# A change to a kernel

A Trainium2 kernel in raw Bass. Each change is traced through the code before it is run; then its result is given, and at the end why.

## The inputs

From the reference program:

~~~python
D_MODEL = 1024
BATCH = 1
SEQ = 256
DEPTH = 1
CHUNK = 64
Q_BLOCK = 128
SSM_WIDTH = D_MODEL // 2
SSM_GROUP = 16
SSM_GROUPS = SSM_WIDTH // SSM_GROUP
SSM_STATE = 64
ATT_HEADS = 4
ATT_SUB_DIM = 64
ATT_V_DIM = 2 * ATT_SUB_DIM
ATT_QK_WIDTH = ATT_HEADS * 2 * ATT_SUB_DIM
ATT_V_WIDTH = ATT_HEADS * ATT_V_DIM
IN_WIDTH = SSM_WIDTH + 2 * ATT_QK_WIDTH + ATT_V_WIDTH + 2 * D_MODEL
N_EXPERTS = 32
TOP_K = 4
D_EXPERT = D_MODEL
SWIGLU_ALPHA = 1.702
SWIGLU_LIMIT = 7.0
MOE_BLOCK = 256
RMS_EPS = 1e-6
kernel_name = "hybrid_s5_diffattn_moe_block"
~~~

The reference program's inputs, by name, type and shape:

~~~text
x: float32 [1, 256, 1024]
norm1_g: float32 [1, 1024]
w_in: float32 [1, 1024, 4096]
b_gate: float32 [1, 2048]
ssm_a_re: float32 [1, 32, 64]
ssm_a_im: float32 [1, 32, 64]
ssm_log_dt: float32 [1, 32]
ssm_b_re: float32 [1, 32, 64, 16]
ssm_b_im: float32 [1, 32, 64, 16]
ssm_c_re: float32 [1, 32, 16, 64]
ssm_c_im: float32 [1, 32, 16, 64]
ssm_d: float32 [1, 512]
ssm_w_glu: float32 [1, 512, 512]
ssm_b_glu: float32 [1, 512]
q_norm_g: float32 [1, 64]
k_norm_g: float32 [1, 64]
lambda_q1: float32 [1, 64]
lambda_k1: float32 [1, 64]
lambda_q2: float32 [1, 64]
lambda_k2: float32 [1, 64]
subln_g: float32 [1, 128]
w_proj_ssm: float32 [1, 512, 1024]
w_proj_att: float32 [1, 512, 1024]
w_out: float32 [1, 1024, 1024]
norm2_g: float32 [1, 1024]
w_router: float32 [1, 1024, 32]
b_router: float32 [1, 32]
w_up: float32 [1, 32, 1024, 2048]
b_up: float32 [1, 32, 2048]
w_down: float32 [1, 32, 1024, 1024]
b_down: float32 [1, 32, 1024]
~~~

## The kernel

This version passes the check below. Parts that the changes do not touch are left out, as marked.

~~~python
import math
from contextlib import ExitStack
import concourse.bass as bass
from concourse import mybir
ALU = mybir.AluOpType
ACT = mybir.ActivationFunctionType
F32 = mybir.dt.float32
I32 = mybir.dt.int32
U32 = mybir.dt.uint32
AX = mybir.AxisListType.X
P = 128
D = 1024
TOK = 256
TT = TOK // P
KT = D // P
G, PS, H = 32, 64, 16
GG = G // 2
S = G * H
L = P // H
NC = TOK // L
HEADS, SUB = 4, 64
AW = HEADS * 2 * SUB
WIN = S + 3 * AW + 2 * D
CHUNK = 64
E, TOPK = 32, 4
SLOTS = 64
EXTRA = TOK * TOPK // (SLOTS + 1)
TURN = E // 2
ALPHA, LIMIT, EPS = 1.702, 7.0, 1e-6
LAMBDA_INIT = 0.8 - 0.6 * math.exp(0.0)
BIG = 1e30
ROUND = 1.5 * 2.0 ** 23
TWO_PI_1 = 6.28125
TWO_PI_2 = 0.0019350051879882812
TWO_PI_3 = 2 * math.pi - TWO_PI_1 - TWO_PI_2
PIECE = 256
PIECES = 25
LC = 3 * E
RING = 3
SEMS = """diag scale_ps ident a_in c_in b_in vec_in d_in lam_in dve_step pool_step x_sq x_var x_rs xn xT_ps xT dt aT_in
 aT_ps cT_ps trig sincos win_t cp_ready u_sb dram_out u_back q_sq v_sb qk_var qk_rs qk_tm wT_ps wT_sb
 kk_ps kk_sb kk_d m_zero m_in cp_zero U_ps U_sb st_ps st_sb sT_ps s_prev y_ps y_sb yT_ps gelu_sq
 gelu_w gelu_s yT glu_ps glu_s yg gate_sb qkT_ps qkT kz_fill score smax prob lam_e lam_n wt w_ps
# ... lines 44 to 50 stand in the diff
        KB = 256
        arena = ctx.enter_context(nc.sbuf_tensor("arena", [P, 207 * KB], F32))
        u_dram = nc.dram_tensor("u_scratch", (TOK, S), F32, kind="Internal").ap()
        table_dram = nc.dram_tensor("table_scratch", (P, 3), I32, kind="Internal").ap()
        def at(kb, *dims):
            n = 1
            for d in dims:
                n *= d
            o = int(kb * KB)
            v = arena[:, o:o + n]
            names = "abcd"[:len(dims)]
            if len(dims) > 1:
                v = v.rearrange(f"p ({' '.join(names)}) -> p {' '.join(names)}",
                                **{k: d for k, d in zip(names, dims)})
            return v
        UT, DT = KT // 2, KT // 4
        SHARED = UT - 2
        ORDER = (SHARED, *range(SHARED), SHARED + 1)
        ORDER_0 = (0, 2, 1, 3)
        ORDER_LAST = (*range(SHARED, UT), *range(SHARED))
        up_w = [[at(16 * j, 2, 2, D) for j in range(UT)] for _ in range(2)]
        up_w[1][SHARED:] = [at(kb, 2, 2, D) for kb in (104, 160)]
        dn_w = [[at(kb, 4, D) for kb in (64, 80)], [at(kb, 4, D) for kb in (176, 120)]]
        CW = 9 * H
        CR = at(0, GG, 2, CW)
# ... lines 76 to 87 left out
        wg = at(68, 4, 4, P)
# ... lines 89 to 130 left out
        iota = at(201.5, 5 * SLOTS)
# ... lines 132 to 153 left out
        lamv = sm(33, 8)
        subg = sm(41, 1)
        qg = sm(42, 1)
        kg = sm(43, 1)
        dts = sm(44, 2)
        pa = sm(48, 4, GG)
        tr = sm(112, 6, GG)
        mg = sm(208, 2, GG)
        qv = sm(240, 2, TT, 8)
        smx = sm(272, 2, 2)
        nmx = sm(276, 2, 2)
        rsum = sm(280, 2, 2)
        rinv = sm(284, 2, 2)
        warm = sm(288, 1)
        hv = sm(454, TT)
        hrs = sm(456, TT)
        g2 = sm(458, KT)
        g2_rows = sm(466, KT)
        xs_right = sm(474, 1)
        e8r, e8i = sm(290, GG), sm(306, GG)
        cfr, cfi = sm(322, GG), sm(338, GG)
        t16 = [sm(354 + 16 * i, GG) for i in range(6)]
        natA = at(158, 4, P)
        lamrow = at(198, 4, SUB)
# ... lines 178 to 185 stand in the diff
        lin_t = at(138, 4 * P)
# ... lines 187 to 193 stand in the diff
        selg = at(197.5, TT, SLOTS)
        R1 = at(192, TT * E)
        wr = at(193, KT, LC)
        brb = at(196, E)
        one_k = at(196.25, TT, E, TOPK)
        gw_k = at(148, TT, E, TOPK)
        lg = at(202.75, TT, E)
        top_v = at(203, TT, 8)
        top_w = at(203.25, TT, 8)
        gw = at(203.5, TT, 2, E)
        rank = at(149, TT, E)
        cnt = at(204, E)
        ovf = at(204.125, E)
        ovt = at(204.25, E)
        cum = at(204.375, E)
        before = at(204.5, E)
        tabf = at(204.625, 16)
        gwT = at(148, TOK)
        h_junk = at(198, 512)
        iota_e = at(197.25, E)
        xrow = at(198, 4 * P)
        table_row = at(150, 3 * P).bitcast(I32)
        top_i = at(203.375, TT * 8).bitcast(U32).rearrange("p (t n) -> p t n", t=TT)
        table_i = at(203.4375, 4).bitcast(I32)
        B = [ctx.enter_context(nc.psum_tensor(f"bank{i}", [P, 512], F32)) for i in range(8)]
# ... lines 219 to 222 left out
        up_in = [[ctx.enter_context(nc.semaphore(f"up{i}_in")) for i in range(UT)]] * 2
        up_in[1] = up_in[0][:SHARED] + [ctx.enter_context(nc.semaphore(f"up{i}_in_odd")) for i in range(SHARED, UT)]
        dn_in = [[ctx.enter_context(nc.semaphore(f"dn{i}_in_{parity}")) for i in range(DT)]
                 for parity in ("even", "odd")]
# ... lines 227 to 259 left out
        w_up, w_dn, b_up = a["w_up"][0], a["w_down"][0], a["b_up"][0]
# ... lines 261 to 265 left out
        def _(sp):
            def load_up_tile(b, e, parity, j):
                sp.dma_start(up_w[parity][j],
                             w_up[bass.ds(e, 1), 2 * P * j:2 * P * (j + 1), :]
                             .rearrange("o (p r) (h n) -> p (o r) h n", r=2, h=2)).then_inc(up_in[parity][j], 16)
            def load_dn(b, e, parity, j):
                sp.dma_start(dn_w[parity][j],
                             w_dn[bass.ds(e, 1), 4 * P * j:4 * P * (j + 1), :]
                             .rearrange("o (p r) n -> p (o r) n", p=P)).then_inc(dn_in[parity][j], 16)
            for t in range(TT):
                sp.dma_start(hx[:, t, :], a["x"][0, P * t:P * t + P, :]).then_inc(x_in[t], 16)
            for dst, src in piece(0):
                sp.dma_start(dst, src).then_inc(slot_in[0], 16)
# ... lines 279 to 285 left out
            for i in (*range(21), PIECES - 1, *range(21, PIECES - 1)):
# ... lines 287 to 299 left out
                if i > 0:
                    for dst, src in piece(i):
                        sp.dma_start(dst, src).then_inc(arrived, 16)
# ... lines 303 to 310 left out
                        sp.dma_start(lamrow[:, n, :], a[name][0:1, :].to_broadcast([P, SUB]))\
                          .then_inc(s["lam_in"], 16)
                if i == 4:
                    skip = a["ssm_d"][0:1, :].rearrange("o (i q n) -> o q i n", i=4, q=4)
                    for q in range(4):
                        sp.dma_start(dB[32 * q:32 * q + 32].rearrange("p i t h -> p i (t h)"),
                                     skip[:, q].to_broadcast([32, 4, 2 * H])).then_inc(s["d_in"], 16)
                if i == 5:
                    sp.dma_start(bgate, a["b_gate"][0].rearrange("(n p) -> p n", p=P),
                                 allow_slow_non_contiguous=True).then_inc(s["vec_in"], 16)
                    sp.dma_start(subg, a["subln_g"][0].rearrange("(p o) -> p o", o=1)).then_inc(s["vec_in"], 16)
                if i == 6:
                    for t in range(4):
                        sp.dma_start(bglu[32 * t:32 * t + 32],
                                     a["ssm_b_glu"][0][P * t:P * t + P].rearrange("(q r) -> r q", q=4),
                                     allow_slow_non_contiguous=True).then_inc(s["vec_in"], 16)
                if i == 7:
                    for t in range(2):
                        for dst, name in ((qg, "q_norm_g"), (kg, "k_norm_g")):
                            sp.dma_start(dst[64 * t:64 * t + 64], a[name][0].rearrange("(p o) -> p o", o=1))\
                              .then_inc(s["vec_in"], 16)
                if i == 16:
                    sp.wait_ge(s["y_ps"], 1)
                    sp.wait_ge(s["yT_ps"], 2)
                for k in ups_after.get(i, ()):
# ... lines 336 to 342 stand in the diff
            for q in range(4):
                sp.dma_start(bup[E * q:E * q + E], b_up[:, 512 * q:512 * q + 512]).then_inc(bup_in, 16)
# ... lines 345 to 350 stand in the diff
                    load_up_tile(b, e, parity, k)
            def load_ahead(b, e, parity):
                sp.wait_ge(s["up_used"], UT * b - UT)
                for k in range(SHARED, UT):
                    load_up_tile(b, e, parity, k)
            def load_downs(b, e, parity):
                for j in range(DT):
                    sp.wait_ge(s["dn_used"], DT * b - 2 * DT + j + 1)
# ... lines 359 to 371 stand in the diff
                    load_up_tile(1, 1, 1, j)
# ... lines 373 to 382 stand in the diff
                load_ahead(b + 1, after, 1)
                load_downs(b + 1, after, 1)
                load_up(b + 1, after_up, 1)
                load_ahead(b + 2, later, 0)
                load_downs(b + 2, later, 0)
            load_up(TURN, expert_of(TURN), 0)
            load_ahead(TURN + 1, expert_of(TURN + 1), 1)
            with sp.Fori(TURN + 1, last_b, 2) as b:
                this, after, later = expert_of(b), expert_of(b + 1), expert_of(b + 2)
                after_up = expert_of(b + 1)
                load_up(b, this, 1)
                load_downs(b, this, 1)
                load_ahead(b + 1, after, 0)
                load_up(b + 1, after_up, 0)
                load_downs(b + 1, after, 0)
                load_ahead(b + 2, later, 1)
            last = expert_of(last_b)
            sp.wait_ge(s["up_used"], UT * last_b - UT + ORDER_LAST.index(0) + 1)
            load_up_tile(last_b, last, 1, 0)
            sp.wait_ge(s["up_used"], UT * last_b - UT + ORDER_LAST.index(1) + 1)
            for r, arrived in enumerate((s["up_tail"], up_in[1][1])):
                sp.dma_start(up_w[1][1][:, r], w_up[bass.ds(last, 1), 2 * P:4 * P, :]
                             .rearrange("o (p r) (h n) -> r p (o h) n", r=2, h=2)[r]).then_inc(arrived, 16)
            sp.wait_ge(s["dn_used"], DT * last_b - 2 * DT + 1)
            load_dn(last_b, last, 1, 0)
            sp.wait_ge(s["dn_used"], DT * last_b - 2 * DT + 2)
            for half, arrived in enumerate((s["dn_tail"], dn_in[1][1])):
# ... lines 410 to 418 left out
        def _(pool):
# ... lines 420 to 424 left out
            pool.memset(warm, 0.0).then_inc(s["warm"], 1)
            pool.wait_ge(s["warm"], 1)
# ... lines 427 to 447 left out
            pool.iota(iota, pattern=[[1, 5 * SLOTS]], base=1, channel_multiplier=0,
# ... lines 449 to 491 left out
            pool.wait_ge(s["lg_ps"], 2)
            for n in range(2):
                pool.dma_start(bdn[E * n:E * n + E, :], a["b_down"][0][:, 512 * n:512 * n + 512]).then_inc(s["bd_in"], 16)
            pool.memset(iota[:, 4 * SLOTS:], 4.0 * TOK).then_inc(s["loop_z"], 1)
# ... lines 496 to 501 left out
        def _(pe):
# ... lines 503 to 507 left out
            def transposes(jobs):
                for dst, src in jobs:
                    last = pe.transpose(dst, src, ident[0:src.shape[0], 0:src.shape[0]])
# ... lines 511 to 543 left out
            for i in range(2, 8):
                if i == 4:
                    pe.wait_ge(s["cT"], 1)
                for t in range(TT):
                    z_piece(i, xnT, 2 * (i // 2) + t, t)
            def gate_tile(n):
# ... lines 550 to 558 left out
                last.then_inc(s["gate_ps"] if n % 2 == 0 else piece_used, 1)
# ... lines 560 to 664 left out
            def glu():
                pe.wait_ge(s["wg"], 1)
                pe.wait_ge(s["yT"], 2)
                for q2 in range(4):
                    for q in range(4):
                        last = pe.matmul(B[q2 // 2][:, TOK * (q2 % 2):TOK * (q2 % 2) + TOK],
                                         wg[:, q, q2, :],
# ... lines 672 to 697 left out
            for n in range(KT):
# ... lines 699 to 702 left out
                if n == 4:
                    pe.wait_ge(s["o_read"], 2)
# ... lines 705 to 727 left out
            def up_bias(b, banks=(0, 1)):
                pe.wait_ge(bup_in, 64)
                pe.wait_ge(s["bsel"], b + 1)
                for n in banks:
                    for h in range(2):
                        rows = slice(E * (2 * h + n), E * (2 * h + n) + E)
                        last = pe.matmul(B[n][64 * h:64 * h + 64, :], bsel[rows, :], bup[rows, :],
# ... lines 735 to 750 left out
            def logits(t, half):
# ... lines 752 to 758 left out
                if half == 1:
                    last.then_inc(s["lg_ps"], 1)
            def ranks(t):
                o = B[6]
                pe.wait_ge(s["routed"], t + 1)
# ... lines 764 to 775 left out
            for t in range(TT):
                for i in range(21, PIECES):
                    piece_arrived(i)
                    c = i - 21
                    if t == 1 and c >= 2:
                        for half in range(2):
# ... lines 782 to 787 left out
                            if c == 3:
                                last.then_inc(s["out_ps"], 1)
# ... lines 790 to 799 left out
                    if c % 2 == 1:
                        last.then_inc(s["out_ps"], 1)
# ... lines 802 to 807 left out
            def gather_first(t, columns=range(2)):
                pe.wait_ge(s["sel"], t + 1)
                for j in columns:
# ... lines 811 to 814 left out
                    if t == TT - 1:
                        last.then_inc(s["first_rows"], 1)
            def turn_first(j):
                pe.wait_ge(s["row_right"] if j else s["row_left"], 1)
# ... lines 819 to 836 left out
                last.then_inc(s["xr_ps"], 1)
            def turn_rows(nth):
                pe.wait_ge(s["xrow"], nth - 1)
                transposes([(B[2][:, P * j:P * j + P], xrow[:, P * j:P * j + P]) for j in range(4)])\
                    .then_inc(s["xg_ps"], 1)
            def scatter(tokens=range(TT), turned=swT, last=False):
                for t in tokens:
                    for n in range(2):
                        r = slice(64 * n, 64 * n + 64)
                        product = pe.matmul(B[4 + 2 * t + n][:, :], turned[r, t, :], y_s[r, :], start=False,
                                            stop=last, skip_group_check=True)
                        if last:
                            product.then_inc(s["summed"], 1)
            def turn_selection(b):
                pe.wait_ge(s["dsel"], b + 1)
                transposes([(B[3][:, P * t:P * t + P], selw[:, t, :]) for t in range(TT)])\
                    .then_inc(s["swt_ps"], 1)
            def turn_weights():
                pe.wait_ge(s["gw"], 1)
                transposes([(B[3][0:2 * E, P * t:P * t + P], gw[:, t].rearrange("p n e -> p (n e)")) for t in range(TT)]).then_inc(s["gT_ps"], 1)
            def weighted_biases():
                pe.wait_ge(s["gT"], 1)
                pe.wait_ge(s["bd_in"], 32)
                for t in range(TT):
                    for n in range(2):
# ... lines 862 to 868 stand in the diff
                    if first and j == 1:
                        pe.wait_ge(s["xg"], 2)
# ... lines 871 to 881 stand in the diff
                    for r, n in (by_bank if j == order[-1] else by_row):
                        if last_block and j == order[-1] and (r, n) == (1, 0):
# ... lines 884 to 890 stand in the diff
                            last.then_inc(s["row_used"], 1)
                        if j == order[-1] and (r, n) == (1, 0):
                            last.then_inc(s["up_half"], 1)
                    last.then_inc(s["up_used"], 1)
                    if last_block and j == order[1]:
                        pe.wait_ge(s["ysb"], b)
                        turn_selection(b)
                    if first and j == ORDER_0[1]:
                        turn_weights()
                if first:
                    pe.wait_ge(s["gT"], 1)
                elif last_block:
                    scatter(tokens=(0,))
                else:
                    pe.wait_ge(s["ysb"], b)
                    scatter()
                if not last_block:
                    turn_selection(b)
                    gather(b + 2)
                pe.wait_ge(s["act"], b + 1)
                pe.wait_ge(s["swT"], b + 1)
                transposes([(B[3][:, P * j:P * j + P], act_s[:, P * j:P * j + P]) for j in range(4)])\
                    .then_inc(s["aT2_ps"], 1)
                if last_block:
                    scatter(tokens=(1,))
                if not last_block:
                    pe.wait_ge(s["glu_sb"], 2 * b + 2)
                    up_bias(b + 1)
                    turn_rows(b + 2)
                pe.wait_ge(s["aT2"], b + 1)
                for k in range(KT):
                    if last_block and k == KT - 4:
                        pe.wait_ge(s["dn_tail"], 16)
                    elif k % 4 == 0 or (last_block and k == KT - 2):
                        pe.wait_ge(dn_in[parity][k // 4], 8 * b + (8 if parity else 16))
                    for n in range(2):
                        last = pe.matmul(B[3][64 * n:64 * n + 64, :], actT[:, k % 4, k // 4, :],
                                         dn_w[parity][k // 4][:, k % 4, 512 * n:512 * n + 512],
                                         start=(k == 0), stop=(k == KT - 1), skip_group_check=True)
                    if k % 4 == 3:
                        last.then_inc(s["dn_used"], 1)
                if first:
                    weighted_biases()
            gather_first(1)
            counts()
            turn_first(0)
            turn_first(1)
            expert_block(0, 0, first=True)
# ... lines 939 to 945 stand in the diff
            expert_block(last_b - 1, 0, next_to_last=True)
            expert_block(last_b, 1, last_block=True)
            pe.wait_ge(s["ysb"], fourth_last + 4)
            scatter(turned=swT_last, last=True)
        @block.scalar
        def _(act):
            act.dma_start(g1, a["norm1_g"][0].rearrange("(k p) -> p k", p=P),
                          allow_slow_non_contiguous=True).then_inc(s["g1_in"], 16)
            act.wait_ge(s["warm"], 1)
            act.activation(warm, warm, ACT.Sqrt)
            for t in range(TT):
                act.wait_ge(x_in[t], 16)
                act.activation(x_junk[:, t, :], hx[:, t, :], ACT.Square, accum_out=xs[:, t:t + 1])\
                    .then_inc(s["x_sq"], 1)
                act.wait_ge(s["x_var"], t + 1)
                act.activation(xr[:, t:t + 1], xs[:, t:t + 1], ACT.Sqrt).then_inc(s["x_rs"], 1)
            act.wait_ge(s["a_in"], 48)
            act.activation(dts[0:GG], dts[0:GG], ACT.Exp).then_inc(s["dt"], 1)
            b_raw = [(dst, src[0].rearrange("(g t) p h -> (t p) g h", t=2))
                     for dst, src in ((br_raw, a["ssm_b_re"]), (bi_raw, a["ssm_b_im"]))]
            act.dma_start(b_raw[0][0], b_raw[0][1]).then_inc(s["b_in"], 16)
            act.wait_ge(s["scale_ps"], 1)
            act.activation(x_scale, B[7][:, 0:TOK], ACT.Copy).then_inc(s["x_rs"], 1)
            act.wait_ge(s["trig"], 1)
# ... lines 970 to 974 left out
            for t in range(TT):
                act.wait_ge(piece_used, 2)
                act.activation(u_tm[:, t, :], B[t][:, :], ACT.Copy, scale=xr[:, t:t + 1]).then_inc(s["u_sb"], 1)
            act.wait_ge(s["lam_e"], 1)
            act.activation(lamv[:, 0:2], lamv[:, 2:4], ACT.Exp).then_inc(s["lam_n"], 1)
            for n, dst in enumerate((q_tm, k_tm)):
                act.wait_ge(piece_used, 4 + 2 * n)
                for t in range(TT):
                    act.activation(dst[:, t, :], B[2 + 2 * n + t][:, :], ACT.Square)\
                        .then_inc(s["q_sq"], 1)
            act.wait_ge(piece_used, 8)
            for t in range(TT):
                act.activation(v_tm[:, t, :], B[6 + t][:, :], ACT.Copy).then_inc(s["v_sb"], 1)
# ... lines 988 to 990 left out
            def gate(n):
                if n % 2 == 0:
                    act.wait_ge(s["gate_ps"], n // 2 + 1)
# ... lines 994 to 999 left out
            for f in range(8):
                act.wait_ge(s["wT_ps"], f + 1)
                act.activation(WIN_M[:, 2 * f:2 * f + 2].rearrange("p a b c -> p (a b c)"),
                               B[4 + f % 4][:, :], ACT.Copy).then_inc(s["wT_sb"], 1)
            act.wait_ge(s["u_back"], 64)
            act.activation(uc2.rearrange("p r s h -> p s r h"), uc.rearrange("p s (r h) -> p s r h", h=H),
                           ACT.Copy).then_inc(s["u_turn"], 1)
            for f in range(2):
                act.wait_ge(s["kk_ps"], f + 1)
                act.activation(KK[:, 2 * f:2 * f + 2].rearrange("p a b c -> p (a b c)"),
                               B[4 + f][:, :], ACT.Copy).then_inc(s["kk_sb"], 1)
            for m in range(2):
                act.wait_ge(s["U_ps"], m + 1)
                act.activation(U[:, 4 * m:4 * m + 4].rearrange("p a b c -> p (a b c)"),
                               B[6 + m][:, :], ACT.Copy).then_inc(s["U_sb"], 1)
            for m in range(2):
                act.wait_ge(s["st_ps"], m + 1)
                act.activation(S_sb[:, 2 * m:2 * m + 2].rearrange("p a b c -> p (a b c)"),
                               B[6 + m][:, :], ACT.Copy).then_inc(s["st_sb"], 1)
            for n in (2, 3, 4):
                gate(n)
            def chunk_outputs():
                for m in range(2):
                    act.wait_ge(s["y_ps"], m + 1)
                    for i in range(2):
                        act.activation(Y_sb[:, :, 2 * m + i].rearrange("p t g h -> p g t h"),
                                       B[6 + m][:, 256 * i:256 * i + 256]
                                       .rearrange("p (g t h) -> p g t h", g=2, h=H),
                                       ACT.Copy).then_inc(s["y_sb"], 1)
# ... lines 1029 to 1043 left out
            def turned(u):
# ... lines 1045 to 1048 left out
                act.activation(wTs[:, u % 2, 0:t + 1, :].rearrange("p a b -> p (a b)"),
                               B[2 + u % 2][:, 0:P * (t + 1)], ACT.Copy).then_inc(s["w_sb"], 1)
            def turned_w_glu():
                act.wait_ge(s["y_ps"], 2)
                act.wait_ge(slot_in[16 % RING], 16 * sum(len(piece(j)) for j in range(16 % RING, 17, RING)))
                for q in range(4):
                    last = act.activation(wg[:, q].rearrange("p c (t r) -> p c t r", t=4),
                                          pv(16)[:, q, :].rearrange("p (t c r) -> p c t r", t=4, c=4), ACT.Copy)
                last.then_inc(s["wg"], 1)
# ... lines 1058 to 1104 left out
            def h_turned(t, half):
                act.wait_ge(s["hT_ps"], 2 * t + half + 1)
                if t == 1:
                    act.wait_ge(s["lg_ps"], 1)
                act.activation(hT[:, 4 * half:4 * half + 4, :],
                               B[4 + half][:, :].rearrange("p (k n) -> p k n", k=4),
                               ACT.Copy).then_inc(s["hT"], 1)
# ... lines 1112 to 1121 left out
            for quarter, total in enumerate((xs2[:, 1, 1:2], xs_right)):
# ... lines 1123 to 1127 left out
                act.activation(hT[:, 4 + 2 * quarter:6 + 2 * quarter, :],
                               B[1 if quarter else 5][:, 0:256].rearrange("p (k n) -> p k n", k=2),
                               ACT.Copy).then_inc(s["hT"], 1)
            h_scale(1)
            act.wait_ge(s["first_rows"], 1)
            act.activation(xrow.rearrange("q (j r p) -> q j r p", j=2, r=2)[:, 0],
                           B[2][:, 0:256].rearrange("q (p r) -> q r p", r=2), ACT.Copy).then_inc(s["row_left"], 1)
            act.wait_ge(s["top_e"], 1)
            for t in range(TT):
                act.activation(top_w[:, t, 0:TOPK], top_v[:, t, 0:TOPK], ACT.Exp,
                               bias=xs[:, t:t + 1], accum_out=xr[:, t:t + 1]).then_inc(s["top_x"], 1)
            def gathered_rows(nth):
                act.wait_ge(s["xr_ps"], nth - 1)
                act.activation(xrow.rearrange("q (j r p) -> q j r p", j=2, r=2),
                               B[2][:, :].rearrange("q (j p r) -> q j r p", j=2, r=2), ACT.Copy).then_inc(s["xrow"], 1)
            def selection_turned(b, home):
                act.wait_ge(s["swt_ps"], b + 1)
                act.activation(home.rearrange("p a b -> p (a b)"), B[3][:, 0:2 * P], ACT.Copy).then_inc(s["swT"], 1)
            def expert_block(b, last_block=False):
                if last_block:
                    selection_turned(b, swT_last)
                for n in range(2):
                    act.wait_ge(s["glu_sb"], 2 * b + n + 1)
                    act.activation(part(sig_t, n), part(glu_t, n), ACT.Sigmoid, scale=ALPHA).then_inc(s["sig"], 1)
                if not last_block:
                    selection_turned(b, swT)
                    gathered_rows(b + 2)
                act.wait_ge(s["aT2_ps"], b + 1)
                act.activation(actT.rearrange("p a b c -> p (a b c)"), B[3][:, :], ACT.Copy)\
                    .then_inc(s["aT2"], 1)
                act.wait_ge(s["dn_used"], DT * b + DT)
                act.activation(y_s, B[3][:, :], ACT.Copy).then_inc(s["ysb"], 1)
            act.wait_ge(s["loop_z"], 1)
            expert_block(0)
            act.wait_ge(s["table_in"], 16)
            fourth_last = act.value_load(table_row[0:1, 2:3], min_val=E - 4, max_val=E + EXTRA - 3)
            last_b = fourth_last + 3
            with act.Fori(1, last_b) as b:
                expert_block(b)
            expert_block(last_b, last_block=True)
        @block.vector
        def _(dve):
            steps = [0]
            def link(ins):
                steps[0] += 1
                ins.then_inc(s["dve_step"], 1)
                dve.wait_ge(s["dve_step"], steps[0])
            TTo, TS, STT = dve.tensor_tensor, dve.tensor_scalar, dve.scalar_tensor_tensor
            def turned(t, half):
                dve.wait_ge(s["xT_ps"], 2 * t + half + 1)
                TTo(xT[:, 4 * half:4 * half + 4, P * t:P * t + P],
                    B[2 * t + half][:, :].rearrange("p (k n) -> p k n", k=4),
                    g1[:, 4 * half:4 * half + 4].unsqueeze(2).to_broadcast([P, 4, P]), ALU.mult)\
                    .then_inc(s["xT"], 1)
            dve.wait_ge(s["g1_in"], 16)
            for t in range(TT):
# ... lines 1184 to 1212 left out
            for ri, dst in enumerate((cTr, cTi)):
                dve.wait_ge(s["cT_ps"], ri + 1)
                v = B[5 + ri][:, :].rearrange("p (g t h) -> p g t h", t=2, h=H)
                for t in range(2):
                    last = dve.tensor_copy(dst[64 * t:64 * t + 64], v[64 * t:64 * t + 64, :, t, :])
            last.then_inc(s["cT"], 1)
            dve.wait_ge(s["cT"], 1)
# ... lines 1220 to 1304 left out
            for n, dst in enumerate((q_tm, k_tm)):
                for t in range(TT):
                    TTo(dst[:, t, :].rearrange("p (g d) -> p g d", d=SUB),
# ... lines 1308 to 1341 left out
            for n, (dst, gain) in enumerate(((qz, qg), (kz, kg))):
                for t in range(TT):
                    dve.wait_ge(s["qkT_ps"], 2 * n + t + 1)
                    for sub in range(2):
                        o = slice(64 * sub, 64 * sub + 64)
                        last = TS(dst[o, sub, :, P * t:P * t + P],
# ... lines 1348 to 1372 left out
            def rows_of(e):
                TS(bsel, ones[:, 0:SLOTS], e_rows[:, bass.ds(e, 1)], None, ALU.mult).then_inc(s["bsel"], 1)
# ... lines 1375 to 1415 left out
            for m in range(2):
                dve.wait_ge(s["o_ms"], m + 1)
                TS(o_rs[:, 2 * m:2 * m + 2, :].rearrange("p a b -> p (a b)"), B[2 + m][:, :],
                   1.0 / P, EPS, ALU.mult, ALU.add).then_inc(s["o_read"], 1)
            dve.wait_ge(s["o_read"], 2)
            dve.reciprocal(o_rs, o_rs).then_inc(s["o_var"], 1)
            link(TS(lamv[:, 5:6], subg, 1.0 - LAMBDA_INIT, None, ALU.mult))
            dve.wait_ge(s["o_rs"], 1)
            for m in range(2):
                last = STT(oT[:, 2 * m:2 * m + 2, :].rearrange("p a b -> p (a b)"), B[4 + m][:, :],
                           lamv[:, 5:6], o_rs[:, 2 * m:2 * m + 2, :].rearrange("p a b -> p (a b)"),
                           ALU.mult, ALU.mult)
            last.then_inc(s["oT"], 1)
            gf = gates.rearrange("p n t -> p (n t)")
            mf = mixT.rearrange("p n t -> p (n t)")
            for f in range(4):
                if f % 2 == 0:
                    dve.wait_ge(s["ps_ssm"], f // 2 + 1)
                else:
                    dve.wait_ge(piece_used, 18 + f // 2)
                last = TTo(mf[:, 512 * f:512 * f + 512], B[f][:, :], gf[:, 512 * f:512 * f + 512], ALU.mult)
            link(last)
            for f in range(4):
                if f % 2 == 0:
                    dve.wait_ge(s["ps_att"], f // 2 + 1)
                else:
                    dve.wait_ge(piece_used, 20 + f // 2)
                m = mtmp[:, f % 2, :]
                link(TTo(m, B[4 + f][:, :], gf[:, 2048 + 512 * f:2048 + 512 * f + 512], ALU.mult))
# ... lines 1445 to 1451 stand in the diff
            def h_add(t, n):
                dve.wait_ge(s["out_ps"], 2 * t + n + 1)
                TTo(hx[:, t, 512 * n:512 * n + 512], hx[:, t, 512 * n:512 * n + 512],
                    B[2 * t + n][:, :], ALU.add).then_inc(s["h"], 1)
            def h_add_quarter(quarter):
                c = 256 * quarter
                dve.wait_ge(s["out_ps"], 4 + quarter)
                TTo(hx[:, 1, 512 + c:768 + c], hx[:, 1, 512 + c:768 + c], B[0 if quarter else 3][:, 0:256], ALU.add)\
                    .then_inc(s["h"], 1)
            def h_variance(t):
                v = hv[:, t:t + 1]
                dve.wait_ge(s["h_sq"], 2 * t + 2)
                link(TTo(v, xs2[:, t, 0:1], xs2[:, t, 1:2], ALU.add))
                if t == 1:
                    dve.wait_ge(s["h_sq"], 5)
                    link(TTo(v, v, xs_right, ALU.add))
                link(TS(v, v, 1.0 / D, EPS, ALU.mult, ALU.add))
                dve.reciprocal(v, v).then_inc(s["h_var"], 1)
            def best_of(t):
                dve.wait_ge(s["lg_ps"], t + 1)
                dve.wait_ge(s["h_rs"], t + 1)
                link(STT(lg[:, t, :], B[6 + t][:, 0:E], hrs[:, t:t + 1], brb, ALU.mult, ALU.add))
                link(dve.max(top_v[:, t, :], lg[:, t, :]))
                link(dve.max_index(top_i[:, t, :], top_v[:, t, :], lg[:, t, :]))
                link(TTo(one_k[:, t], iota_e.unsqueeze(2).to_broadcast([P, E, TOPK]),
                         top_i[:, t, 0:TOPK].unsqueeze(1).to_broadcast([P, E, TOPK]), ALU.is_equal))
# ... lines 1478 to 1483 stand in the diff
                dve.wait_ge(s["rk_ps"], t + 1)
                STT(rank[:, t], B[6][:, E * t:E * t + E], 1.0, R1[:, E * t:E * t + E], ALU.add, ALU.mult)\
                    .then_inc(s["rank"], 1)
                dve.wait_ge(s["rank"], t + 1)
                TS(selg[:, t, :], iota[:, 0:SLOTS], rank[:, t, 0:1], hrs[:, t:t + 1], ALU.is_equal, ALU.mult)\
                    .then_inc(s["sel"], 1)
            best_of(0)
            ranked(0)
            h_add_quarter(0)
            h_add_quarter(1)
            h_variance(1)
            best_of(1)
            ranked(1)
            TS(xs, top_v[:, :, 0], -1.0, None, ALU.mult).then_inc(s["top_e"], 1)
            def one_hot(dst, e, first, weighted):
                copies = 2 if weighted else 1
                for t in range(TT):
                    last = TS(dst[:, t, :].rearrange("p (d n) -> p d n", d=copies),
                              iota[:, bass.ds(first, SLOTS)].unsqueeze(1).to_broadcast([P, copies, SLOTS]),
                              rank[:, t, bass.ds(e, 1)],
                              gw[:, t, 0, bass.ds(e, 1)] if weighted else hrs[:, t:t + 1],
                              ALU.is_equal, ALU.mult)
                return last
            def gathered(nth):
                dve.wait_ge(s["xg_ps"], nth + 1)
                TTo(xg.rearrange("p (n j) c -> p j n c", n=2),
                    B[2][:, :].rearrange("p (j n c) -> p j n c", j=4, n=2),
                    g2_rows.rearrange("p (n j) -> p j n", n=2).unsqueeze(3).to_broadcast([P, 4, 2, SLOTS]),
                    ALU.mult).then_inc(s["xg"], 1)
            def expert_block(b, this, after):
                if this is None:
                    dve.wait_ge(s["xg_ps"], 2)
                else:
                    dve.wait_ge(s["xr_ps"], b)
                if this is not None:
                    one_hot(selw, *this, True).then_inc(s["dsel"], 1)
                if after is not None:
                    one_hot(selg, *after, False).then_inc(s["sel"], 1)
                    dve.wait_ge(s["bup_used"], b + 1)
                    rows_of(after[0])
                for n in range(2):
                    if n == 0:
                        dve.wait_ge(s["up_half"], b + 1)
                    else:
                        dve.wait_ge(s["up_used"], UT * b + UT)
                    v = B[n][:, :].rearrange("p (j r two) -> p two r j", r=4, two=2)
                    TS(part(glu_t, n), v[:, 0], LIMIT, None, ALU.min)
                    TS(part(lin_t, n), v[:, 1], LIMIT, -LIMIT, ALU.min, ALU.max).then_inc(s["glu_sb"], 1)
                    dve.wait_ge(s["glu_sb"], 2 * b + n + 1)
                    STT(part(lin_t, n), part(lin_t, n), 1.0, part(glu_t, n), ALU.add, ALU.mult)\
                        .then_inc(s["gated"], 1)
                for n in range(2):
                    dve.wait_ge(s["gated"], 2 * b + n + 1)
                    dve.wait_ge(s["sig"], 2 * b + n + 1)
                    last = TTo(part(act_s, n), part(lin_t, n), part(sig_t, n), ALU.mult)
                last.then_inc(s["act"], 1)
                if after is not None:
                    gathered(b + 2)
            dve.wait_ge(s["first_rows"], 2)
            dve.tensor_copy(xrow.rearrange("q (j r p) -> q j r p", j=2, r=2)[:, 1],
                            B[3][:, 0:256].rearrange("q (p r) -> q r p", r=2)).then_inc(s["row_right"], 1)
            for j in range(2):
                dve.wait_ge(s["xg_ps"], j + 1)
                TTo(xg.rearrange("p (n j r) c -> p j r n c", n=2, j=2)[:, j],
                    B[2 + j][:, 0:256].rearrange("p (r n c) -> p r n c", r=2, n=2),
                    g2_rows.rearrange("p (n j r) -> p j r n", n=2, j=2)[:, j].unsqueeze(3)
                    .to_broadcast([P, 2, 2, SLOTS]), ALU.mult).then_inc(s["xg"], 1)
# ... lines 1551 to 1566 left out
            link(TS(ovf, cnt, float(SLOTS), None, ALU.is_gt))
            link(STT(ovf, cnt, 2.0 * SLOTS, ovf, ALU.is_gt, ALU.add))
            link(STT(ovf, cnt, 3.0 * SLOTS, ovf, ALU.is_gt, ALU.add))
# ... lines 1570 to 1577 left out
            link(TS(tabf[:, 5:6], tabf[:, 0:1], float(E), 4.0 * SLOTS, ALU.is_ge, ALU.mult))
            link(TS(tabf[:, 0:1], tabf[:, 0:1], float(E - 1), None, ALU.min))
            link(TTo(tabf[:, 1:2], iop, tabf[:, 1:2], ALU.subtract))
            link(TS(tabf[:, 1:2], tabf[:, 1:2], 1.0, float(SLOTS), ALU.add, ALU.mult))
            link(TS(tabf[:, 3:4], tabf[:, 3:4], -1.0, 1.0, ALU.mult, ALU.add))
            link(TTo(tabf[:, 1:2], tabf[:, 1:2], tabf[:, 3:4], ALU.mult))
            link(TS(tabf[:, 1:2], tabf[:, 1:2], 0.0, 3.0 * SLOTS, ALU.max, ALU.min))
# ... lines 1585 to 1593 left out
            expert_block(0, None, (1, 0))
            dve.wait_ge(s["table_in"], 16)
            fourth_last = dve.value_load(table_row[0:1, 2:3], min_val=E - 4, max_val=E + EXTRA - 3)
            last_b = fourth_last + 3
            def entry(b):
                return [dve.value_load(table_row[0:1, bass.ds(3 * b + n, 1)], min_val=0, max_val=m)
                        for n, m in ((0, E - 1), (1, 4 * SLOTS))]
            with dve.Fori(1, last_b) as b:
                expert_block(b, entry(b), entry(b + 1))
            expert_block(last_b, entry(last_b), None)
# ... lines 1604 to 1608 left out
_INS = ["x", "norm1_g", "w_in", "b_gate", "ssm_a_re", "ssm_a_im", "ssm_log_dt", "ssm_b_re", "ssm_b_im",
        "ssm_c_re", "ssm_c_im", "ssm_d", "ssm_w_glu", "ssm_b_glu", "q_norm_g", "k_norm_g", "lambda_q1",
        "lambda_k1", "lambda_q2", "lambda_k2", "subln_g", "w_proj_ssm", "w_proj_att", "w_out", "norm2_g",
        "w_router", "b_router", "w_up", "b_up", "w_down", "b_down"]
# ... lines 1613 to 1626 left out
~~~

## The check

Each version is built for the chip and then run in the instruction-level simulator with its race detector on. The run must end, and the outputs must be finite and agree with the reference within bounds. A version can fail by a data race, a semaphore race, a deadlock, NaN or inf, wrong values, a read of memory that it has not written, or a refusal by the build. The simulator fills memory that was never written with NaN and refuses most reads of bytes that still belong to an earlier tile.

## Change 1, to the kernel above

~~~diff
--- before.py
+++ after.py
@@ -44,7 +44,7 @@
  w_sb oT_ps o_sq o_ms o_var o_rs oT ps_ssm ps_att mixed h h_sq h_var h_rs wr_g hT_ps hT lg_ps top_e
  top_x gw rk_ps gT_ps gT bd_in bsel table_in table sel xr_ps xrow xg_ps xg swt_ps swT glu_sb
  sig act aT2_ps aT2 ysb summed up_used dn_used bup_used dsel fin fin_out wr_in loop_z u_turn
- up_tail dn_tail wg gated first_rows row_left row_right cT g1_in gate_ps out_ps rank routed o_read row_used up_half warm""".split()
+ ahead_in up_tail dn_tail wg gated first_rows row_left row_right cT g1_in gate_ps out_ps rank routed o_read row_used up_half warm""".split()
 def mixer_and_experts(nc, a, out):
     ctx = ExitStack()
     with ctx:
@@ -178,8 +178,9 @@
         hT = at(152, KT, P)
         def part(tile, n):
             return tile.rearrange("p (r n j) -> p n r j", r=4, n=2)[:, n]
+        ahead_row = [at(152, 512), at(154, 512), at(144, 512), at(158, 512)]
         bup = at(156, 512)
-        bsel = at(158, SLOTS)
+        bsel = at(149.25, SLOTS)
         bdn = at(194, 512)
         xg = at(192, KT, SLOTS)
         glu_t = at(136, 4 * P)
@@ -187,7 +188,7 @@
         act_s = lin_t
         sig_t = at(140, 4 * P)
         actT = at(142, 4, 2, SLOTS)
-        y_s = at(144, 4 * P)
+        y_s = at(142, 4 * P)
         selw = at(146, TT, P)
         swT = at(147, TT, P)
         swT_last = at(148, TT, P)
@@ -336,7 +337,13 @@
                     load_up_tile(0, 0, 0, k)
                 for j in downs_after.get(i, ()):
                     load_dn(0, 0, 0, j)
+            def load_row(dst, e, r):
+                return sp.dma_start(dst, w_up[e, 0:2 * P, :].rearrange("(p r) (h n) -> r p h n", r=2, h=2)[r])
+            def load_ahead_part(q):
+                sp.dma_start(ahead_row[q], w_up[1, 0:2 * P, 512 * q:512 * q + 512]
+                             .rearrange("(p r) n -> r p n", r=2)[0]).then_inc(s["ahead_in"], 16)
             sp.wait_ge(s["mixed"], 4)
+            load_ahead_part(3)
             load_up_tile(1, 1, 1, SHARED + 1)
             load_dn(1, 1, 1, 0)
             sp.wait_ge(s["out_ps"], 3)
@@ -345,6 +352,10 @@
             load_dn(1, 1, 1, 1)
             sp.wait_ge(s["out_ps"], 5)
             load_up_tile(1, 1, 1, SHARED)
+            load_ahead_part(2)
+            sp.wait_ge(s["lg_ps"], 2)
+            for q in range(2):
+                load_ahead_part(q)
             def load_up(b, e, parity, order=ORDER):
                 for k in range(SHARED):
                     sp.wait_ge(s["up_used"], UT * b - UT + order.index(k) + 1)
@@ -359,13 +370,10 @@
                     load_dn(b, e, parity, j)
             def expert_of(b):
                 return sp.value_load(table_row[0:1, bass.ds(3 * b, 1)], min_val=0, max_val=E - 1)
-            for r in range(2):
-                if r == 0:
-                    sp.wait_ge(s["row_used"], 1)
-                else:
-                    sp.wait_ge(s["up_used"], 1)
-                sp.dma_start(up_w[1][0][:, r], w_up[1, 0:2 * P, :].rearrange("(p r) (h n) -> r p h n", r=2, h=2)[r])\
-                    .then_inc(up_in[1][0], 16)
+            sp.wait_ge(s["row_used"], 1)
+            load_row(up_w[1][0][:, 0], 1, 1).then_inc(s["ahead_in"], 16)
+            sp.wait_ge(s["up_used"], 1)
+            load_row(up_w[0][0][:, 1], 2, 1).then_inc(up_in[0][0], 16)
             for nth, j in enumerate(ORDER_0[1:]):
                 sp.wait_ge(s["up_used"], nth + 2)
                 if j < SHARED:
@@ -373,10 +381,19 @@
                 else:
                     load_up_tile(2, 2, 0, j)
             load_downs(2, 2, 0)
+            sp.wait_ge(s["up_used"], UT + ORDER.index(0) + 1)
+            load_row(up_w[0][0][:, 0], 2, 0).then_inc(up_in[0][0], 16)
+            sp.wait_ge(s["up_used"], UT + ORDER.index(1) + 1)
+            load_up_tile(2, 2, 0, 1)
+            load_ahead(3, 3, 1)
+            load_downs(3, 3, 1)
+            load_up(3, 3, 1)
+            load_ahead(4, 4, 0)
+            load_downs(4, 4, 0)
             sp.wait_ge(s["table_in"], 16)
             fourth_last = sp.value_load(table_row[0:1, 2:3], min_val=E - 4, max_val=E + EXTRA - 3)
             last_b = fourth_last + 3
-            with sp.Fori(2, TURN, 2) as b:
+            with sp.Fori(4, TURN, 2) as b:
                 this, after, later = expert_of(b), expert_of(b + 1), expert_of(b + 2)
                 after_up = expert_of(b + 1)
                 load_up(b, this, 0)
@@ -862,7 +879,7 @@
                         rows = slice(E * n, E * n + E)
                         pe.matmul(B[4 + 2 * t + n][:, :], gwT[rows, P * t:P * t + P], bdn[rows, :],
                                   start=True, stop=False, skip_group_check=True)
-            def expert_block(b, parity, first=False, next_to_last=False, last_block=False):
+            def expert_block(b, parity, first=False, ahead=False, next_to_last=False, last_block=False):
                 pe.wait_ge(s["xg"], 1 if first else b + 2)
                 order = ORDER_0 if first else ORDER_LAST if last_block or next_to_last else ORDER
                 for j in order:
@@ -871,11 +888,18 @@
                     if last_block and j == order[-1]:
                         pass
                     elif j < SHARED:
-                        pe.wait_ge(up_in[parity][j], 16 * b + (32 if j == 0 and not first else 16))
+                        if ahead and j == 0:
+                            pe.wait_ge(s["ahead_in"], 80)
+                        else:
+                            pe.wait_ge(up_in[parity][j], 16 * b + 16)
                     else:
                         pe.wait_ge(up_in[parity][j], 8 * b + (8 if parity else 16))
                     by_row = [(r, n) for r in range(2) for n in range(2)]
                     by_bank = [(r, n) for n in range(2) for r in range(2)]
+                    rows = [[up_w[parity][j][:, r, q // 2, 512 * (q % 2):512 * (q % 2) + 512] for q in range(4)]
+                            for r in range(2)]
+                    if ahead and j == 0:
+                        rows = [ahead_row, rows[0]]
                     if last_block and j == order[-1]:
                         by_bank = by_row
                         pe.wait_ge(s["up_tail"], 16)
@@ -884,7 +908,7 @@
                             pe.wait_ge(up_in[parity][j], 16 * b + 16)
                         for h in range(2):
                             last = pe.matmul(B[n][64 * h:64 * h + 64, :], xg[:, 2 * j + r, :],
-                                             up_w[parity][j][:, r, h, 512 * n:512 * n + 512],
+                                             rows[r][2 * h + n],
                                              start=False, stop=(j == order[-1] and r == 1),
                                              skip_group_check=True)
                         if first and j == 0 and (r, n) == by_row[1]:
@@ -939,7 +963,9 @@
             pe.wait_ge(s["table_in"], 16)
             fourth_last = pe.value_load(table_row[0:1, 2:3], min_val=E - 4, max_val=E + EXTRA - 3)
             last_b = fourth_last + 3
-            with pe.Fori(1, last_b - 2, 2) as b:
+            expert_block(1, 1, ahead=True)
+            expert_block(2, 0)
+            with pe.Fori(3, last_b - 2, 2) as b:
                 expert_block(b, 1)
                 expert_block(b + 1, 0)
             expert_block(last_b - 2, 1)
@@ -1445,7 +1471,6 @@
                 TTo(mf[:, 512 * f:512 * f + 512], mf[:, 512 * f:512 * f + 512], m, ALU.add)\
                     .then_inc(s["mixed"], 1)
             dve.wait_ge(s["mixed"], 4)
-            rows_of(0)
             dve.wait_ge(s["wr_in"], 64)
             TTo(wr[:, :, 0:E], wr[:, :, 0:E], g2.unsqueeze(2).to_broadcast([P, KT, E]), ALU.mult)\
                 .then_inc(s["wr_g"], 1)
@@ -1478,6 +1503,7 @@
                 dve.tensor_reduce(R1[:, E * t:E * t + E], one_k[:, t], AX, ALU.add).then_inc(s["routed"], 1)
             h_add(0, 0)
             h_add(0, 1)
+            rows_of(0)
             h_variance(0)
             h_add(1, 0)
             def ranked(t):
~~~

### Trace

1. The diff, in order.
- SEMS gains `ahead_in`.
- `ahead_row`: four 2 KiB pieces at 152, 154, 144 and 158 KiB.
- `bsel` moves from 158 to 149.25.
- `y_s` moves from 144 to 142.
- SP gains `load_row` and `load_ahead_part`; parts 3, 2, 0, 1 are issued before the blocks.
- SP loads expert 1 row 1 into slot row 0, and expert 2 row 1 into slot row 1, on `ahead_in` and `up_in[0][0]`.
- SP peels the loads of experts 2 to 4; its loop starts at 4.
- PE `expert_block` gains `ahead`, a new wait for tile 0 and a `rows` table.
- PE peels blocks 1 and 2; its loop starts at 3.
- DVE moves `rows_of(0)` after `h_add(0, 1)`.

2. `ahead_in`. Four parts give 4 × 16 = 64, and `load_row(up_w[1][0][:, 0], 1, 1)` gives 16 more: 80. PE waits `pe.wait_ge(s["ahead_in"], 80)`. Could early engine completions of one DMA satisfy it for another? 80 is the complete sum of the five, so all must have landed. The Trainium skill's DMA page says that only the full count means the data is there, and this is the full count.

3. Addresses of `ahead_row`. Each piece is 512 floats, 2 KiB. 152–156 is `hT` (8 × 128 floats, 4 KiB); SP writes there after `lg_ps` reaches 2, when both logit groups have read `hT`. 144–146 is the old `y_s`, now vacant in the block phase. 158–160 held `bsel`, now moved, and early on `natA`. 156–158 stays `bup`. Earlier tenants of 144 and 158 are partly in lines left out.

4. `bsel` at 149.25 takes 64 floats, 0.25 KiB: 149.25–149.5. `rank` is 2 × 32 floats at 149, ending at 149.25. `table_row` starts at 150, and `swT_last` ends at 149. No overlap among the printed names. Does moving `rows_of(0)` starve PE? `up_bias` writes B[0] and B[1], the banks that `h_add(0, 0)` and `h_add(0, 1)` read, so a bias issued after those reads fits the new place; the call for block 0 is in lines left out.

5. Row contents. Part q holds row 0, columns 512q to 512q+511. PE uses `rows[r][2 * h + n]`: h=1, n=0 gives q=2, column 1024, which is h=1, n=0 in the `(h n)` split. For r=1 the table takes `rows[0]`, the views of slot row 0, where expert 1 row 1 was loaded. The contraction partner is `xg[:, 2*j + r, :]` with j=0. The values match.

6. `up_in[0][0]`, shared by both parities. Block 0: 16, wait 16. Block 1 uses `ahead_in`. Block 2 receives two row loads of 16: 16 + 32 = 48, wait 16·2 + 16 = 48. Block 3: 64, wait 64. The former extra 16 from block 1 is replaced exactly. `up_in[·][1]` gets 32 in block 1 and 48 in block 2, also matching.

7. Overwrites of slot 0. `row_used` 1 frees row 0 of block 0's tile; `up_used` 1 frees row 1, since `ORDER_0` begins with tile 0. Block 1 reads tile 0 from slot row 0 only; expert 2 row 0 is loaded after `up_used` ≥ 4 + ORDER.index(0) + 1 = 6 with ORDER = (2, 0, 1, 3), so tile 0 is done. Tile 1 waits for 7. `load_ahead(3, 3, 1)` waits for 8, the end of block 1; `load_ahead(4, 4, 0)` waits for 12. `load_downs(3)` waits for `dn_used` 3 and 4, and `load_downs(4)` for 5 and 6. Each wait is met by an earlier block, so no cycle appears.

8. Trips. SP covers 2, 3 and parts of 4, then `Fori(4, TURN, 2)` opens with `load_up(b, this, 0)` for 4. PE runs 1 and 2 and then loops from 3, keeping the odd parity of the first body. No block is lost.

9. `y_s = at(142, 4 * P)` is 512 floats, 142–144. `actT = at(142, 4, 2, SLOTS)` is also 512 floats at 142–144. The two are now the same bytes. Does ACT's `y_s` write hurt `actT`? ACT waits `dn_used` ≥ DT·b + DT, after all down matmuls have read `actT`. Closed by that wait.

10. The opposite direction: may ACT write `actT` of block b while PE still reads `y_s` of block b−1? In a middle block, say b = 5, PE does `pe.wait_ge(s["ysb"], b)`, `scatter()` for both tokens, and later the transposes that do `.then_inc(s["aT2_ps"], 1)`. ACT writes `actT` only after `act.wait_ge(s["aT2_ps"], b + 1)`. The TensorE page states that matmuls start and complete in program order, so the scatters are finished. Middle blocks are safe.

11. The last block differs. There PE issues `scatter(tokens=(0,))`, then the transposes with the `aT2_ps` increment, and then:
`if last_block: scatter(tokens=(1,))`
This reads `y_s[r, :]` of block last_b − 1 in two matmuls, n = 0 and 1, both after the increment. ACT in `expert_block(last_b, last_block=True)` waits only for `aT2_ps` ≥ last_b + 1 and then issues `act.activation(actT..., B[3][:, :], ACT.Copy)`, writing 142–144.

12. Could something else hold ACT back? Its preceding waits are `swt_ps`, `glu_sb` twice, and `aT2_ps`. `swt_ps` comes from `turn_selection`, issued before the scatter; `glu_sb` comes from DVE after `up_half` and `up_used`, also before. None is raised by or after the token-1 scatter. PE's next wait, `pe.wait_ge(s["aT2"], b + 1)`, orders PE after ACT's write and not ACT after the scatter. Formerly `y_s` sat at 144, so these accesses were disjoint.

13. The race stands on every run, because the last block always executes: PE's read of `y_s` and ACT's write of `actT` touch the same SBUF bytes with nothing between them. If ACT wins, the token-1 sum also picks up transposed activations, but the detector meets the unordered pair at that point. The counts, row contents and loop bounds of steps 2 to 8 show no earlier failure. The forecast is a data race in the last expert block.

Verdict before the run: it fails with a data race (chance of passing: 4 in 100).

### Result

The version failed with a data race.

~~~text
RaceCondition: Single-core race (core 0)
WRITE(arena) without proper synchronization with prior op READ(arena) which is PE instruction #2850, but this WRITE is only synchronized with PE instructions through #2849.
Prior Instruction I-2344 :  PE Matmult out=[dt.float32@bank6_set:[[512, 128], [1, 512]]] in=[dt.float32@arena_set+36352:[[52992, 64], [1, 512]], dt.float32@arena_set+37760:[[52992, 64], [1, 128]]] start_tensor_calc=False stop_tensor_calc=False tile_size=(64, 128) tile_position=(0, 0) 
Current Instruction I-2666 : ACT Activation wait:S[aT2_ps]>=R[Activation_tmp_2649] out=[dt.float32@arena_set+36352:[[52992, 128], [1, 512]]] in=[dt.float32@bank3_set:[[512, 128], [1, 512]], 0, 1, 0] func=ActivationFunctionType.Copy  update:S[aT2]++1
~~~

## Trying a fix

Step 11 found it: PE #2850 reads `y_s` at 36352 (142 KiB) with `swT` at 37760, into bank 6, while ACT's `actT` write is ordered only through #2849. Both token scatters must precede the `aT2_ps` increment; that keeps the freed 144 KiB for `ahead_row`.

~~~diff
--- before.py
+++ after.py
@@ -925,5 +925,5 @@
                     pe.wait_ge(s["gT"], 1)
                 elif last_block:
-                    scatter(tokens=(0,))
+                    scatter()
                 else:
                     pe.wait_ge(s["ysb"], b)
@@ -936,6 +936,4 @@
                 transposes([(B[3][:, P * j:P * j + P], act_s[:, P * j:P * j + P]) for j in range(4)])\
                     .then_inc(s["aT2_ps"], 1)
-                if last_block:
-                    scatter(tokens=(1,))
                 if not last_block:
                     pe.wait_ge(s["glu_sb"], 2 * b + 2)
~~~

All four scatter matmuls of block last_b − 1 now come before the transposes, so ACT's wait on `aT2_ps` covers every read of `y_s`, as in middle blocks. `ysb` was already awaited at `order[1]`, and `swT` survives because the last selection goes to `swT_last`. No count or address changes, and no new wait can close a cycle. The remaining risk is a later fault near the end that the race hid. Chance of passing: 91 in 100.

The patched version passed the check.

The run confirms that the write to `actT` is now ordered after both token scatters of block last_b − 1's `y_s`, and that the check meets no later fault; the patched version was not run on a chip. The patch cures the fault. It gives up the overlap of the token-1 scatter with ACT's copy. "Must precede" is too strict. With separate bytes no order is needed, and with shared bytes the late scatter could raise a semaphore of its own that ACT awaits before it writes `actT`. The scatter could also go between the `act` wait and the transposes.

## Why change 1 failed

A semaphore orders only what precedes its increment; the code and the message show this rule at work. In the passing kernel `y_s` lay at 144, so the late scatter and ACT's write touched different bytes.

A chip could be harmed: the Trainium skill's architecture page calls unsynced concurrent access a real hazard, and `y_s` could be overwritten before its matmul read it. The failing version was not run on a chip.

The trace in hindsight. Steps 11 and 12 decided it, and they hold. The counts of steps 2, 6 and 7 agree when recounted.

Steps 3 and 4 rested partly on left-out lines: earlier tenants of 144 and 158, and the bias call for block 0. Step 4 also did not mention that `h_add_quarter(1)` reads B[0] later. The pass of the patched version, with those lines unchanged, settles these doubts for the simulator.

To carry over. When a buffer is moved onto another's bytes, check every path, specialised ones such as a last iteration included, for reads of one buffer that come after the increment that releases the other's writer and that no other wait orders before the write.
